# A change to a kernel

A Trainium2 kernel in Tile. Each change is traced through the code before it is run; then its result is given, and at the end why.

## The inputs

From the reference program:

~~~python
D_MODEL = 1024
BATCH = 1
SEQ = 512
DEPTH = 1
HEAD_DIM = 64
SB_HEADS = 8
DIL_PAIRS = ((128, 1), (512, 4), (2048, 16))
DIL_HEADS_PER_GROUP = 4
DIL_HEADS = DIL_HEADS_PER_GROUP * len(DIL_PAIRS)
SB_WIDTH = SB_HEADS * HEAD_DIM
DIL_WIDTH = DIL_HEADS * HEAD_DIM
DIL_OUT_WIDTH = DIL_HEADS_PER_GROUP * HEAD_DIM
IN_WIDTH = 3 * SB_WIDTH + 3 * DIL_WIDTH + 2 * D_MODEL
D_FF = ((8 * D_MODEL + 3 * 256 - 1) // (3 * 256)) * 256
Q_BLOCK = 128
RMS_EPS = 1e-6
ALIBI_MAX_BIAS = 8.0
SPLITS = tuple(int(c) for c in np.cumsum([SB_WIDTH, SB_WIDTH, SB_WIDTH, DIL_WIDTH, DIL_WIDTH, DIL_WIDTH, D_MODEL]))
kernel_name = "hybrid_stickbreak_dilated_gated"
_drawn_inputs = setup_inputs
def setup_inputs(seed: int = 0) -> dict:
    key = jax.random.key(seed)
    ks = jax.random.split(key, 11)
    f32 = jnp.float32
    def nrm(k, shape, fan_in):
        return jax.random.normal(k, shape, f32) * (fan_in ** -0.5)
    return {
        "x": jax.random.normal(ks[0], (BATCH, SEQ, D_MODEL), f32),
        "norm_mix_g": 1.0 + 0.01 * jax.random.normal(ks[1], (DEPTH, D_MODEL), f32),
        "w_in": nrm(ks[2], (DEPTH, D_MODEL, IN_WIDTH), D_MODEL),
        "w_sb_up": nrm(ks[3], (DEPTH, SB_WIDTH, D_MODEL), SB_WIDTH),
        "w_dil_up": nrm(ks[4], (DEPTH, DIL_OUT_WIDTH, D_MODEL), DIL_OUT_WIDTH),
        "w_out": nrm(ks[5], (DEPTH, D_MODEL, D_MODEL), D_MODEL),
        "norm_ffn_g": 1.0 + 0.01 * jax.random.normal(ks[6], (DEPTH, D_MODEL), f32),
        "w_ffn_in": nrm(ks[7], (DEPTH, D_MODEL, 2 * D_FF), D_MODEL),
        "w_ffn_out": nrm(ks[8], (DEPTH, D_FF, D_MODEL), D_FF),
        "norm_final_g": 1.0 + 0.01 * jax.random.normal(ks[9], (D_MODEL,), f32),
    }
def setup_inputs(seed=0):
    import zlib
    import numpy as np
    out = dict(_drawn_inputs(seed))
    spreads = {}
    factors = {'norm_mix_g': 8.0, 'norm_ffn_g': 7.821, 'norm_final_g': 5.701}
    for name, (base, spread) in spreads.items():
        noise = np.random.default_rng([zlib.crc32(name.encode()), seed]).standard_normal(out[name].shape)
        drawn = base * np.exp(spread * noise) if base else spread * noise
        out[name] = __import__('jax').numpy.asarray(drawn.astype(out[name].dtype))
    for name, factor in factors.items():
        out[name] = (out[name] * factor).astype(out[name].dtype)
    return out
~~~

## The kernel

This version passes the check below.

~~~python
import math
from contextlib import ExitStack, nullcontext
import concourse.bass as bass
import concourse.bass_isa as bass_isa
import concourse.tile as tile
from concourse import mybir
from concourse._compat import with_exitstack
from concourse.masks import make_identity
F32 = mybir.dt.float32
F32R = mybir.dt.float32r
BF16 = mybir.dt.bfloat16
AF = mybir.ActivationFunctionType
ALU = mybir.AluOpType
P = 128
S = 512
D = 1024
KD = D // P
DFF = 2816
KF = DFF // P
EPS = 1e-6
NEG = -(2.0 ** 100)
NOSYNC = mybir.DependencyInfo(mybir.DependencyClass.NoSync, mybir.DependencyReason.SCHED_ONLY)
BANKS = {"proj": 2, "att": 3}
RAW, NQ, N4, N2, NS = 3, 16, 9, 6, 4
@with_exitstack
def trunk_kernel(ctx, tc, xT, gains, w_in, w_up, w_o, w_f, w_d, bias, out):
    nc = tc.nc
    V, A, G, T = nc.vector, nc.scalar, nc.gpsimd, nc.tensor
    cp = ctx.enter_context(tc.tile_pool(name="cp", bufs=1))
    wp = ctx.enter_context(tc.tile_pool(name="wp", bufs=3))
    xp = ctx.enter_context(tc.tile_pool(name="xp", bufs=1))
    pp = ctx.enter_context(tc.tile_pool(name="pp", bufs=2, space=bass.MemoryType.PSUM))
    def pair(name):
        return pp.tile([P, 2, S], F32, tag="att", name=name, bufs=BANKS["att"])
    def bank(tag, name):
        if tag == "proj":
            return pp.tile([P, S], F32, tag=tag, name=name, bufs=BANKS[tag])
        return pair(name)[:, 0, :]
    warm = cp.tile([P, P], BF16)
    V.memset(warm, 0.0)
    pw = bank("proj", "warm")
    for _ in range(9):
        T.matmul(pw, warm, warm.unsqueeze(1).to_broadcast([P, 4, P]), start=True, stop=True)
    A.preload_act_table_set("natural_log_exp_and_others")
    chunks = []
    def add_chunks(ap, n, per):
        for i in range(n):
            chunks.append((ap[i], per))
    add_chunks(w_in, 46, 1024)
    add_chunks(w_up, 8, 768)
    add_chunks(w_o, 8, 1024)
    add_chunks(w_f, 44, 1024)
    for f in range(KD):
        for o, n in ((0, 1024), (1024, 1024), (2048, 768)):
            chunks.append((w_d[f][:, o:o + n], n))
    raws, parts = {}, {}
    state = {"dma": 0, "split": 0}
    def dma_chunk(i):
        ap, n = chunks[i]
        r = wp.tile([P, 1024], F32, tag="raw", name=f"raw{i}", bufs=RAW)
        nc.sync.dma_start(out=r[:, :n], in_=ap)
        raws[i] = r
    def split_chunk(i):
        n = chunks[i][1]
        r = raws.pop(i)
        hi = wp.tile([P, 1024], F32R, tag="whi", name=f"whi{i}")
        lo = wp.tile([P, 1024], F32R, tag="wlo", name=f"wlo{i}")
        A.copy(hi[:, :n], r[:, :n])
        V.tensor_tensor(out=lo[:, :n], in0=r[:, :n], in1=hi[:, :n].bitcast(F32), op=ALU.subtract)
        parts[i] = (hi, lo)
    def weights(i, ahead=2):
        with tc.high_priority() if i > 4 else nullcontext():
            while state["split"] <= min(i + ahead, len(chunks) - 1):
                j = state["split"]
                while state["dma"] <= min(j + 2, len(chunks) - 1):
                    dma_chunk(state["dma"])
                    state["dma"] += 1
                split_chunk(j)
                state["split"] += 1
        return parts[i]
    def mm3(ps, shi, slo, mhi, mlo, first, last):
        T.matmul(ps, shi, mhi, start=first, stop=False)
        T.matmul(ps, shi, mlo, start=False, stop=False)
        T.matmul(ps, slo, mhi, start=False, stop=last)
    def split_to(hi, lo, src):
        A.copy(hi, src)
        V.tensor_tensor(out=lo, in0=src, in1=hi.bitcast(F32), op=ALU.subtract)
    xh, xl = [], []
    sqp = ctx.enter_context(tc.tile_pool(name="sqp", bufs=2))
    gt = cp.tile([P, 24], F32)
    nc.gpsimd.dma_start(out=gt, in_=gains)
    def norm_split(k, x, gcol, hi, lo):
        g = gt[:, gcol + k:gcol + k + 1]
        i = A.mul(hi, x, g)
        V.scalar_tensor_tensor(out=lo, in0=x, scalar=g, in1=hi.bitcast(F32), op0=ALU.mult, op1=ALU.subtract)
        return i
    def norm_square(k, x, acc, name):
        sq = acc if k == 0 else sqp.tile([P, S], F32, tag="sq", name=f"sq{name}_{k}")
        A.activation(sq, x, AF.Square)
        if k:
            G.tensor_tensor(out=acc, in0=acc, in1=sq, op=ALU.add)
    attp = tc.tile_pool(name="attp", bufs=1)
    ap_ = attp.__enter__()
    def wide(name, dt=F32):
        return ap_.tile([P, 2, S], dt, tag="t4", name=name, bufs=N4)
    def small(name, dt=F32):
        return ap_.tile([P, S], dt, tag="t2", name=name, bufs=N2)
    acc1 = cp.tile([P, S], F32, tag="acc", name="acc1")
    for i in range(2):
        raws[i] = wp.tile([P, 1024], F32, tag="raw", name=f"raw{i}", bufs=RAW)
        parts[i] = tuple(wp.tile([P, 1024], F32R, tag=f"w{t}", name=f"w{t}{i}") for t in ("hi", "lo"))
    state.update(dma=2, split=2)
    xw = []
    for k in range(KD):
        if k % 2 == 0:
            cs = slice(k * P, (k + 2) * P)
            for i in range(2):
                nc.sync.dma_start(out=raws[i][:, cs], in_=w_in[i][:, cs])
                if i == 0:
                    xw.append(wide(f"x{k // 2}"))
                    nc.sync.dma_start(out=xw[-1][:, 0, :], in_=xT[k])
        else:
            nc.sync.dma_start(out=xw[-1][:, 1, :], in_=xT[k])
    for k in range(KD):
        cs = slice(k * P, (k + 2) * P)
        if k % 2 == 0:
            split_to(parts[0][0][:, cs], parts[0][1][:, cs], raws[0][:, cs])
        hi = xp.tile([P, S], F32R, tag=f"xh{k}", name=f"xh{k}")
        lo = xp.tile([P, S], F32R, tag=f"xl{k}", name=f"xl{k}")
        last_split = norm_split(k, xw[k // 2][:, k % 2, :], 0, hi, lo)
        if k % 2 == 0:
            split_to(parts[1][0][:, cs], parts[1][1][:, cs], raws[1][:, cs])
        xh.append(hi)
        xl.append(lo)
    with tc.high_priority():
        for x in xw:
            i = A.activation(x, x, AF.Square)
            tc.add_manual_dep(i.ins, last_split.ins.name, NOSYNC, reason="issue order")
        V.tensor_tensor(out=xw[0], in0=xw[0], in1=xw[1], op=ALU.add)
        V.tensor_tensor(out=xw[2], in0=xw[2], in1=xw[3], op=ALU.add)
        V.tensor_tensor(out=xw[0], in0=xw[0], in1=xw[2], op=ALU.add)
        V.tensor_tensor(out=acc1, in0=xw[0][:, 0, :], in1=xw[0][:, 1, :], op=ALU.add)
    ident = cp.tile([P, P], F32)
    make_identity(nc, ident)
    idb = cp.tile([P, P], BF16)
    V.tensor_copy(idb, ident)
    ones = cp.tile([P, P], F32)
    G.memset(ones, 1.0)
    mh = cp.tile([P, 8], F32)
    G.memset(mh, -0.5)
    tri0 = small("tri0")[:, :P]
    G.memset(tri0, -1.0)
    G.affine_select(out=tri0, in_=tri0, pattern=[[-1, P]], compare_op=ALU.is_ge, fill=0.0, base=0, channel_multiplier=1)
    tri = cp.tile([P, P], F32R)
    V.tensor_copy(tri, tri0)
    mask0 = small("mask0")[:, :2 * P].rearrange("p (a b) -> p a b", a=2)
    G.memset(mask0, NEG)
    G.affine_select(out=mask0, in_=mask0, pattern=[[0, 2], [-1, P]], compare_op=ALU.is_ge, fill=0.0, base=0, channel_multiplier=1)
    mask = cp.tile([P, 2, P], BF16)
    V.tensor_copy(mask, mask0)
    def blk(t, kind, c):
        if kind == 0:
            return t[:, c * P:(c + 1) * P]
        return t.rearrange("p (i c) -> p c i", c=4)[:, c, :]
    def row_factors(acc, sq, n, name, ps=None):
        if ps is None:
            ps = bank("att", f"ss{name}")
        for t in (acc, sq):
            for j in range(n if t is not None else 0):
                T.matmul(ps[:, j:j + 1], blk(t, j // 4, j % 4), ones[:, 0:1], start=t is acc and j == 0,
                         stop=t is sq or sq is None, skip_group_check=True)
        ms = cp.tile([P, 8], F32, tag="ms", name=f"ms{name}")
        V.tensor_scalar(out=ms[:, :n], in0=ps[:, :n], scalar1=1.0 / D, scalar2=EPS, op0=ALU.mult, op1=ALU.add)
        r = cp.tile([P, 8], F32, tag="r", name=f"r{name}")
        G.tensor_tensor(out=r[:, :n], in0=ms[:, :n], in1=mh[:, :n], op=ALU.pow)
        return r
    def broadcast_rows(r, c0, n, name, ps=None):
        dg = sqp.tile([P, S], F32, tag="sq", name=f"dg{name}")
        for c in range(n):
            d = dg[:, c * P:(c + 1) * P]
            if c % 2:
                A.mul(d, ident, r[:, c:c + 1])
            else:
                V.tensor_scalar_mul(d, ident, r[:, c:c + 1])
        if ps is None:
            ps = bank("att", f"rb{name}")
        T.matmul(ps[:, :n * P], ones, dg[:, :n * P], start=True, stop=True)
        return ps
    ticks, steps = [0], []
    free = [0] * BANKS["att"]
    def can_take():
        return min(free) <= ticks[0]
    def take(name):
        assert can_take()
        free.remove(min(free))
        free.append(1 << 30)
        return pair(name)
    def give(after):
        free.remove(1 << 30)
        free.append(ticks[0] + after)
    def start(gen, after=0):
        steps.append([ticks[0] + after, gen])
    def tick(n=1):
        ticks[0] += n
        for s in list(steps):
            if (s[0]() if callable(s[0]) else ticks[0] >= s[0]):
                try:
                    w = next(s[1])
                    s[0] = w if callable(w) else ticks[0] + w
                except StopIteration:
                    steps.remove(s)
    rows = {}
    def row_steps():
        p = take("rows")
        with tc.high_priority():
            rows["r1"] = row_factors(acc1, None, 8, "1", p[:, 0, :])
        yield 7
        give(3)
        with tc.high_priority():
            rbp = broadcast_rows(rows["r1"], 0, 4, "1", p[:, 1, :])
            rows["rb"] = cp.tile([P, S], F32, tag="rb", name="rb1")
            V.tensor_copy(rows["rb"], rbp)
    ci = [0]
    def next_weights(ahead=2):
        w = weights(ci[0], ahead)
        ci[0] += 1
        return w
    def product(ps, mh_, ml_, w, nk, first=True, last=True, k0=0, between={}):
        hi, lo = w
        for k in range(nk):
            cs = slice(k * P, (k + 1) * P)
            mm3(ps, hi[:, cs], lo[:, cs], mh_[k0 + k], ml_[k0 + k], first and k == 0, last and k == nk - 1)
            tick()
            if k in between:
                with tc.high_priority():
                    between[k]()
    def proj_feature(name, scale=None, ps=None, blocks=False):
        if ps is None:
            ps = bank("proj", f"pj{name}")
            product(ps, xh, xl, next_weights(), KD)
        rb = rows["rb"]
        o = ap_.tile([P, S], F32, tag="qk", name=name, bufs=NQ)
        view = (lambda t, out=False: t.rearrange("p (c i) -> p i c" if out else "p (i c) -> p i c", c=4)) if blocks else (lambda t, out=False: t)
        with tc.high_priority():
            if scale is None:
                V.tensor_tensor(out=view(o, True), in0=view(ps), in1=view(rb), op=ALU.mult)
            else:
                V.scalar_tensor_tensor(out=view(o, True), in0=view(ps), scalar=scale, in1=view(rb), op0=ALU.mult, op1=ALU.mult)
        return o
    def proj_token(name, kind, wide_, pairs=0):
        v = ap_.tile([P, 4, wide_], F32, tag=name, name=name)
        nk = 1024 // wide_
        if wide_ == 512:
            banks = []
            for i in range(pairs):
                while not can_take():
                    tick()
                p = take(f"pv{name}{i}")
                banks += [p[:, 0, :], p[:, 1, :]]
            banks += [bank("proj", f"pv{name}{c}") for c in range(len(banks), 4)]
            order = [(j, c) for j in range(KD // nk) for c in range(4)]
            w = {}
        else:
            w = {0: next_weights(), 1: next_weights(1)}
            order = [(j, c) for c in range(4) for j in range(KD // nk)]
            banks = {}
        for j, c in order:
            if j not in w:
                w[j] = next_weights()
            if c not in banks if wide_ != 512 else False:
                banks[c] = bank("proj", f"pv{name}{c}")
            ps = banks[c][:, :wide_]
            whi, wlo = w[j]
            for i in range(nk):
                k = j * nk + i
                cs = slice(i * wide_, (i + 1) * wide_)
                mm3(ps, blk(xh[k], kind, c), blk(xl[k], kind, c), whi[:, cs], wlo[:, cs], k == 0, k == KD - 1)
                tick()
            if j == KD // nk - 1:
                with tc.high_priority():
                    A.mul(v[:, c, :], ps, rows["r1"][:, 4 * kind + c:4 * kind + c + 1])
        for i in range(pairs if wide_ == 512 else 0):
            give(4)
        return v
    o_hi, o_lo = {}, {}
    def split_out(i, name, src):
        if i < 4:
            hi = ap_.tile([P, S], F32R, tag=f"oh{name}", name=f"oh{name}")
            lo = ap_.tile([P, S], F32R, tag=f"ol{name}", name=f"ol{name}")
        else:
            hi, lo = (ap_.tile([P, S], F32R, tag="st", name=f"o{t}{name}", bufs=NS) for t in "hl")
        split_to(hi, lo, src)
        o_hi[i], o_lo[i] = hi, lo
    hs = [slice(0, 64), slice(64, 128)]
    def sb_pair(n, q, k, v, hb, done):
        def scores(name, parts):
            ps = take(f"z{n}{name}")
            for i, (a, o) in enumerate(parts):
                for h in range(2):
                    T.matmul(ps[:, h, o:o + S - a * P], k[hs[h], a * P:(a + 1) * P], q[hs[h], a * P:], start=i == 0, stop=False, skip_group_check=True)
            for h in range(2):
                diag = ps[:, h, :].rearrange("p (a b) -> p a b", b=P)
                diag = diag[:, 0:4:3, :] if len(parts) == 2 else diag[:, 0:1, :]
                T.matmul(diag, idb, mask[:, :len(parts)], start=False, stop=False, skip_group_check=True)
            return ps
        def breaks(name, ps, w):
            new = wide if w == S else lambda nm, dt=F32: small(nm, dt).rearrange("p (h q) -> p h q", h=2)
            ps = ps[:, :, :w]
            t, hi, lo = new(f"t{n}{name}"), new(f"h{n}{name}", F32R), new(f"l{n}{name}", F32R)
            A.activation(t, ps, AF.Abs)
            A.activation(t, t, AF.Exp, scale=-1.0)
            A.activation(t, t, AF.Ln, bias=1.0)
            V.scalar_tensor_tensor(out=t, in0=ps, scalar=0.0, in1=t, op0=ALU.max, op1=ALU.add)
            split_to(hi, lo, t)
            return ps, t, hi, lo, lambda: new(f"e{n}{name}")
        def weigh(ps, t, hi, lo, new):
            for m in (hi, lo):
                for h in range(2):
                    T.matmul(ps[:, h, :], tri, m[:, h, :], start=False, stop=m is lo, skip_group_check=True)
            e = new()
            A.activation(e, ps, AF.Exp)
            return e
        def side(o, lhs, rhs, first):
            for h in range(2):
                T.matmul(o[hs[h]], lhs(h), rhs[:, h, :], start=first, stop=False, skip_group_check=True)
        yield can_take
        bx = breaks("x", scores("x", [(1, 0), (3, 384)]), S)
        t0 = ticks[0]
        yield 2
        yield can_take
        by = breaks("y", scores("y", [(2, 0)]), 256)
        yield 2
        yield can_take
        bz = breaks("z", scores("z", [(0, 0)]), S)
        t1 = ticks[0]
        yield max(14 - (t1 - t0), 1)
        ex = weigh(*bx)
        give(4)
        yield max(t1 + 14 - ticks[0], 3)
        ey = weigh(*by)
        give(4)
        yield 4
        ez = weigh(*bz)
        give(4)
        val = lambda a: lambda h: v()[:, a, (hb + h) * 64:(hb + h + 1) * 64]
        one = lambda h: ones[:, :64]
        yield lambda: v() is not None
        yield can_take
        pb = take(f"b{n}")
        side(pb[:, 1, 0:384], one, bx[1][:, :, 0:384], True)
        side(pb[:, 1, 384:512], one, bx[1][:, :, 384:512], False)
        side(pb[:, 0, 256:512], one, by[1], True)
        f = wide(f"f{n}").rearrange("p a b -> p (a b)")[:, 256:1024]
        A.activation(f, pb.rearrange("p a b -> p (a b)")[:, 256:1024], AF.Exp, scale=-1.0)
        side(pb[:, 0, 0:256], val(2), ey, False)
        done.append(n)
        yield 3
        yield can_take
        pa = take(f"a{n}")
        side(pa[:, 1, 0:384], val(1), ex[:, :, 0:384], True)
        side(pa[:, 1, 384:512], val(3), ex[:, :, 384:512], False)
        side(pa[:, 0, :], val(0), ez, True)
        o = small(f"o{n}")
        A.copy(o[:, :P], pa[:, 0, :P])
        V.tensor_tensor(out=o[:, P:], in0=pa[:, 0, P:], in1=f[:, 256:640], op=ALU.mult)
        V.tensor_tensor(out=o[:, P:], in0=pa[:, 1, 0:384], in1=o[:, P:], op=ALU.add)
        V.tensor_tensor(out=o[:, 256:], in0=o[:, 256:], in1=f[:, 0:256], op=ALU.mult)
        V.tensor_tensor(out=o[:, 256:], in0=pb[:, 0, 0:256], in1=o[:, 256:], op=ALU.add)
        V.tensor_tensor(out=o[:, 384:], in0=o[:, 384:], in1=f[:, 640:768], op=ALU.mult)
        V.tensor_tensor(out=o[:, 384:], in0=pa[:, 1, 384:512], in1=o[:, 384:], op=ALU.add)
        give(6)
        give(6)
        split_out(n, f"s{n}", o)
    def by_token(t):
        return t.rearrange("p h (c i) -> p h i c", c=4)
    def by_block(t):
        return t.rearrange("p h (i c) -> p h i c", c=4)
    def dil_pair(n, q, k, v):
        cb = [slice(c * P, (c + 1) * P) for c in range(4)]
        tl = [None] * 4
        for g in (1, 2, 0, 3):
            yield can_take
            ps = take(f"d{n}{g}")
            gq, c0 = g % 3, g // 3
            for c in range(c0, 4):
                for h in range(2):
                    T.matmul(ps[:, h, cb[c]], k[gq][hs[h], cb[c - c0]], q[gq][hs[h], cb[c]], start=True, stop=True)
            tl[g] = wide(f"p{n}{g}")
            vt = lambda y: y[:, :, c0 * P:].rearrange("p h (c i) -> p h c i", i=P)
            V.tensor_tensor(out=vt(tl[g]), in0=vt(ps), in1=bt[:, 2 * n:2 * n + 2, g, :].unsqueeze(2).to_broadcast([P, 2, 4 - c0, P]), op=ALU.add)
            give(5)
            yield 4
        t0, t1, t2, t3 = tl
        m, mb = wide(f"m{n}"), wide(f"mb{n}")
        V.tensor_tensor(out=mb, in0=t1, in1=t2, op=ALU.max)
        V.tensor_tensor(out=by_block(m), in0=by_block(t0), in1=by_token(mb), op=ALU.max)
        V.tensor_tensor(out=m[:, :, P:], in0=m[:, :, P:], in1=t3[:, :, P:], op=ALU.max)
        flat = lambda y: y.rearrange("p h s -> p (h s)")
        G.partition_all_reduce(flat(mb), flat(m), P, bass_isa.ReduceOp.max)
        for g in (1, 2, 0, 3):
            t = tl[g]
            if g in (1, 2):
                V.tensor_tensor(out=by_token(t), in0=by_token(t), in1=by_block(mb), op=ALU.subtract)
                A.activation(t, t, AF.Exp)
            else:
                s = slice(P * (g // 3), S)
                V.tensor_tensor(out=t[:, :, s], in0=t[:, :, s], in1=mb[:, :, s], op=ALU.subtract)
                A.activation(t[:, :, s], t[:, :, s], AF.Exp)
        V.tensor_tensor(out=m, in0=t1, in1=t2, op=ALU.add)
        V.tensor_tensor(out=by_block(mb), in0=by_block(t0), in1=by_token(m), op=ALU.add)
        V.tensor_tensor(out=mb[:, :, P:], in0=mb[:, :, P:], in1=t3[:, :, P:], op=ALU.add)
        yield 36
        yield lambda: v() is not None
        yield can_take
        pn = take(f"n{n}")
        for g in (1, 2, 0, 3):
            o = pn[:, int(g in (1, 2)), :]
            for c in range(g // 3, 4):
                for h in range(2):
                    cl = (2 * n + h) * 64
                    T.matmul(o[hs[h], cb[c]], v()[g % 3][:, c - g // 3, cl:cl + 64], tl[g][hs_all, h, cb[c]],
                             start=g < 2 and c == 0, stop=g > 1 and c == 3, skip_group_check=True)
        yield can_take
        pl = take(f"dl{n}")[:, 0, :]
        for h in range(2):
            T.matmul(pl[hs[h]], ones[:, :64], mb[:, h, :], start=True, stop=True)
        rl, nb = small(f"rl{n}"), small(f"nb{n}")
        A.copy(nb, pn[:, 1, :])
        V.reciprocal(rl, pl)
        nt = small(f"nt{n}")
        one = lambda t: t.unsqueeze(1)
        V.tensor_tensor(out=by_block(one(nt)), in0=by_block(one(pn[:, 0, :])), in1=by_token(one(nb)), op=ALU.add)
        V.tensor_tensor(out=rl, in0=nt, in1=rl, op=ALU.mult)
        give(6)
        give(6)
        split_out(4 + n, f"d{n}", rl)
    hs_all = slice(0, P)
    vals = {}
    done = []
    bt = None
    def sb_all():
        for n in range(4):
            yield lambda: f"k{n}" in vals
            yield 4
            yield from sb_pair(n, vals[f"q{n}"], vals[f"k{n}"], lambda: vals.get("vs"), 2 * n, done)
    def dil_all():
        nonlocal bt
        yield lambda: len(done) == 4
        bt = ap_.tile([P, 4, 512], F32, tag="vs", name="bt").rearrange("p a (b c) -> p a b c", b=4)
        nc.gpsimd.dma_start(out=bt.rearrange("p a b c -> p (a b c)"), in_=bias)
        yield 12
        for n in range(2):
            yield lambda: f"dk{n}2" in vals
            yield 4
            yield from dil_pair(n, [vals[f"dq{n}{g}"] for g in range(3)], [vals[f"dk{n}{g}"] for g in range(3)], lambda: vals.get("vd"))
    def project(n):
        vals[f"q{n}"] = proj_feature(f"sq{n}", 0.125)
        vals[f"k{n}"] = proj_feature(f"sk{n}")
    def project_dil(n):
        for g in range(3):
            vals[f"dq{n}{g}"] = proj_feature(f"dq{g}{n}", 0.125, blocks=g > 0)
            vals[f"dk{n}{g}"] = proj_feature(f"dk{g}{n}", blocks=g > 0)
    pf = take("first")
    first = [pf[:, i, :] for i in range(2)]
    w = [next_weights(1 - i) for i in range(2)]
    for j in range(KD):
        for i in range(2):
            cs = slice(j * P, (j + 1) * P)
            mm3(first[i], w[i][0][:, cs], w[i][1][:, cs], xh[j], xl[j], j == 0, j == KD - 1)
    def first_steps():
        yield from row_steps()
        give(3)
        vals["q0"] = proj_feature("sq0", 0.125, first[0])
        vals["k0"] = proj_feature("sk0", None, first[1])
    start(first_steps(), 10)
    start(sb_all())
    start(dil_all())
    vals["vs"] = proj_token("vs", 0, 512, 1)
    project(1)
    project(2)
    project_dil(0)
    project(3)
    vd = [proj_token("vd0", 0, 256)]
    v12 = proj_token("vd12", 1, 512, 1)
    vals["vd"] = vd + [v12[:, :, 0:256], v12[:, :, 256:512]]
    project_dil(1)
    gs, gd = [], []
    for f in range(KD):
        gs.append(proj_feature(f"gs{f}"))
        gd.append(proj_feature(f"gd{f}"))
    while steps:
        tick()
    mhi, mlo = [], []
    for f in range(KD):
        whi, wlo = next_weights()
        pu = pair(f"up{f}")
        p1, p2 = pu[:, 0, :], pu[:, 1, :]
        product(p1, o_hi, o_lo, (whi, wlo), 4)
        product(p2, o_hi, o_lo, (whi[:, 512:], wlo[:, 512:]), 2, k0=4)
        A.activation(gs[f], gs[f], AF.Sigmoid)
        A.activation(gd[f], gd[f], AF.Sigmoid)
        V.tensor_tensor(out=gs[f], in0=p1, in1=gs[f], op=ALU.mult)
        V.tensor_tensor(out=gd[f], in0=p2, in1=gd[f], op=ALU.mult)
        V.tensor_tensor(out=gs[f], in0=gs[f], in1=gd[f], op=ALU.add)
        hi = xp.tile([P, S], F32R, tag=f"xh{f}", name=f"mh{f}")
        lo = xp.tile([P, S], F32R, tag=f"xl{f}", name=f"ml{f}")
        split_to(hi, lo, gs[f])
        mhi.append(hi)
        mlo.append(lo)
    attp.__exit__(None, None, None)
    fp = ctx.enter_context(tc.tile_pool(name="fp", bufs=1))
    x2, uh, ul = [], [], []
    acc2 = cp.tile([P, S], F32, tag="acc", name="acc2")
    xall = fp.tile([P, KD, S], F32)
    for f in range(KD):
        x = xall[:, f, :]
        nc.gpsimd.dma_start(out=x, in_=xT[f])
        ps = bank("proj", f"po{f}")
        product(ps, mhi, mlo, next_weights(), KD)
        V.tensor_tensor(out=x, in0=ps, in1=x, op=ALU.add)
        hi = fp.tile([P, S], F32R, tag=f"uh{f}", name=f"uh{f}")
        lo = fp.tile([P, S], F32R, tag=f"ul{f}", name=f"ul{f}")
        norm_split(f, x, 8, hi, lo)
        norm_square(f, x, acc2, "2")
        x2.append(x)
        uh.append(hi)
        ul.append(lo)
    def row_sums():
        rows["r2"] = row_factors(acc2, None, 4, "2")
    def row_spread():
        rows["rb2"] = cp.tile([P, S], F32, tag="rb", name="rb2")
        V.tensor_copy(rows["rb2"], broadcast_rows(rows["r2"], 0, 4, "2"))
    hh, hl = [], []
    for i in range(KF):
        pf = pair(f"pf{i}")
        with tc.manual_schedule(engines={mybir.EngineType.PE}) if i == 0 else nullcontext():
            product(pf[:, 0, :], uh, ul, next_weights(), KD)
            product(pf[:, 1, :], uh, ul, next_weights(), KD, between={} if i else {0: row_sums, 6: row_spread})
        rb2 = rows["rb2"]
        ab = fp.tile([P, 2, S], F32, tag="fab", name=f"fab{i}", bufs=2)
        V.tensor_tensor(out=ab, in0=pf, in1=rb2.unsqueeze(1).to_broadcast([P, 2, S]), op=ALU.mult)
        a = ab[:, 0, :]
        A.activation(a, a, AF.Silu)
        V.tensor_tensor(out=a, in0=a, in1=ab[:, 1, :], op=ALU.mult)
        if i < KD:
            hi = xp.tile([P, S], F32R, tag=f"xh{i}", name=f"hh{i}")
            lo = xp.tile([P, S], F32R, tag=f"xl{i}", name=f"hl{i}")
        else:
            hi = fp.tile([P, S], F32R, tag=f"hh{i}", name=f"hh{i}")
            lo = fp.tile([P, S], F32R, tag=f"hl{i}", name=f"hl{i}")
        split_to(hi, lo, a)
        hh.append(hi)
        hl.append(lo)
    acc3 = cp.tile([P, S], F32, tag="acc", name="acc3")
    def finish_block(f, ps, cs):
        x = x2[f][:, cs]
        V.tensor_tensor(out=x, in0=ps[:, cs], in1=x, op=ALU.add)
        if f < KD - 1:
            sq = acc3 if f == 0 else sqp.tile([P, S], F32, tag="sq", name=f"sq3_{f}")
            A.activation(sq, x, AF.Square)
            if f:
                G.tensor_tensor(out=acc3, in0=acc3, in1=sq, op=ALU.add)
        else:
            A.activation(lsq[:, cs], x, AF.Square)
        A.mul(x, x, gt[:, 16 + f:17 + f])
    for f in range(KD - 1):
        ps = bank("proj", f"pd{f}")
        for j, nk in ((0, 8), (8, 8), (16, 6)):
            product(ps, hh, hl, next_weights(), nk, j == 0, j == 16, k0=j)
        finish_block(f, ps, slice(0, S))
    ws = [next_weights(2 - j) for j in range(3)]
    lsq = sqp.tile([P, S], F32, tag="sq", name="lsq")
    hs = S // 2
    def scale_rows(half, rb3, parts):
        cs = slice(half * hs, (half + 1) * hs)
        if half:
            rs3 = sqp.tile([P, S], F32, tag="sq", name="rs3")[:, :hs]
            A.copy(rs3, rb3)
        for eng, f, n in parts:
            y = xall[:, f:f + n, cs]
            if eng is G:
                for j in range(n):
                    G.tensor_tensor(out=y[:, j], in0=y[:, j], in1=rs3, op=ALU.mult)
                continue
            V.tensor_tensor(out=y, in0=y, in1=rb3.unsqueeze(1).to_broadcast([P, n, hs]), op=ALU.mult)
        for i, (_, f, n) in enumerate(parts):
            (nc.scalar if half and i % 2 else nc.sync).dma_start(out=out[half, :, f:f + n, :], in_=xall[:, f:f + n, cs])
    def half_sums(half):
        cs = slice(half * hs, (half + 1) * hs)
        rows[half] = row_factors(acc3[:, cs], lsq[:, cs], 2, f"3{half}")
    def half_spread(half):
        return broadcast_rows(rows[half], 0, 2, f"3{half}")[:, :hs]
    def first_half():
        scale_rows(0, half_spread(0), [(V, 0, 2), (V, 2, 2), (V, 4, 2), (V, 6, 2)])
    order = tc.manual_schedule(engines={mybir.EngineType.PE})
    order.__enter__()
    for half in range(2):
        cs = slice(half * hs, (half + 1) * hs)
        ps = bank("proj", f"pd7{half}")
        for w, j, nk in zip(ws, (0, 8, 16), (8, 8, 6)):
            product(ps[:, cs], [t[:, cs] for t in hh], [t[:, cs] for t in hl], w, nk, j == 0, j == 16, k0=j,
                    between={0: {5: lambda: half_sums(0)}, 8: {6: first_half}}.get(j, {}) if half else {})
        finish_block(KD - 1, ps, cs)
    pw = bank("proj", "warm2")
    for _ in range(4):
        T.matmul(pw, warm, warm.unsqueeze(1).to_broadcast([P, 4, P]), start=True, stop=True)
    half_sums(1)
    scale_rows(1, half_spread(1), [(V, 0, 1), (V, 1, 2), (V, 3, 2), (G, 6, 2), (V, 5, 1)])
    order.__exit__(None, None, None)
def _layout(inputs, np):
    def feature(w, cols):
        k = w.shape[0] // P
        return w[:, cols].reshape(k, P, P).transpose(1, 0, 2).reshape(P, k * P)
    def token(w, wide):
        n = D * wide // (P * 1024)
        return list(w.reshape(n, D // (P * n), P, wide).transpose(0, 2, 1, 3).reshape(n, P, 1024))
    def fb(c0, i):
        return slice(c0 + i * P, c0 + (i + 1) * P)
    w = inputs["w_in"][0]
    ch = []
    def sb(n):
        return [feature(w, fb(0, n)), feature(w, fb(512, n))]
    def dil(n):
        return [feature(w, fb(c, 2 * g + n)) for g in range(3) for c in (1536, 2304)]
    ch += sb(0) + token(w[:, 1024:1536], 512) + sb(1) + sb(2) + dil(0) + sb(3)
    ch += token(w[:, 3072:3328], 256) + token(w[:, 3328:3840], 512) + dil(1)
    for f in range(KD):
        ch.append(feature(w, fb(3840, f)))
        ch.append(feature(w, fb(4864, f)))
    wf, wd = inputs["w_ffn_in"][0], inputs["w_ffn_out"][0]
    fch = []
    for i in range(KF):
        fch.append(feature(wf, fb(0, i)))
        fch.append(feature(wf, fb(DFF, i)))
    up = [np.concatenate([feature(inputs["w_sb_up"][0], fb(0, f)), feature(inputs["w_dil_up"][0], fb(0, f))], axis=1) for f in range(KD)]
    gains = [inputs[n].reshape(KD, P).transpose(1, 0) for n in ("norm_mix_g", "norm_ffn_g", "norm_final_g")]
    return {
        "in_xT_dram": inputs["x"][0].transpose(1, 0).reshape(KD, P, S),
        "in_gains_dram": np.concatenate(gains, axis=1),
        "in_w_in_dram": np.stack(ch),
        "in_w_up_dram": np.stack(up),
        "in_w_out_dram": np.stack([feature(inputs["w_out"][0], fb(0, f)) for f in range(KD)]),
        "in_w_ffn_in_dram": np.stack(fch),
        "in_w_ffn_out_dram": np.stack([feature(wd, fb(0, f)) for f in range(KD)]),
    }
def _alibi(np):
    slopes = np.exp2(-8.0 * np.arange(1, 13, dtype=np.float32) / np.float32(12)).astype(np.float32)
    kk, qq = np.arange(P)[:, None], np.arange(P)[None, :]
    t = np.zeros((P, 4, 4, P), np.float32)
    for h in range(4):
        same = (kk % 4) == (qq % 4)
        cases = [
            (slopes[h], qq - kk, qq >= kk, 1),
            (slopes[4 + h], qq - kk, qq >= kk, 4),
            (slopes[8 + h], qq // 4 - kk // 4, same & (qq >= kk), 16),
            (slopes[h], P + qq - kk, kk >= qq, 1),
        ]
        for g, (sl, dist, ok, dil) in enumerate(cases):
            t[:, h, g, :] = np.where(ok, -(sl * (dist * dil).astype(np.float32)), np.float32(-1e30))
    return t.reshape(P, 16 * P)
def kernel(**inputs):
    import numpy as np
    import concourse.bacc as bacc
    from concourse.bass_utils import run_bass_kernel_spmd
    inputs = {n: np.asarray(a) for n, a in inputs.items()}
    arrays = {n: np.ascontiguousarray(a) for n, a in _layout(inputs, np).items()}
    arrays["in_bias_dram"] = _alibi(np)
    nc = bacc.Bacc("TRN2", target_bir_lowering=False, num_devices=1)
    args = [nc.dram_tensor(n, a.shape, mybir.dt.from_np(a.dtype), kind="ExternalInput").ap() for n, a in arrays.items()]
    args.append(nc.dram_tensor("out_0_dram", (2, P, KD, S // 2), F32, kind="ExternalOutput").ap())
    with tile.TileContext(nc, schedule_with_timeline_sim=True) as tc:
        trunk_kernel(tc, *args)
    r = run_bass_kernel_spmd(nc, [arrays], core_ids=[0])
    got = r.results[0]["out_0_dram"]
    return np.ascontiguousarray(got.transpose(0, 3, 2, 1)).reshape(1, S, D)
~~~

## The check

Each version is built for the chip and then run in the instruction-level simulator with its race detector on. The run must end, and the outputs must be finite and agree with the reference within bounds. A version can fail by a data race, a semaphore race, a deadlock, NaN or inf, wrong values, a read of memory that it has not written, or a refusal by the build. The simulator fills memory that was never written with NaN and refuses most reads of bytes that still belong to an earlier tile. Tile gives a tile its slot at its first write; tiles of one tag take their slots in the order in which the code first writes them, while other ready work may be reordered; a deadlock over slots is found when the kernel is built.

## Change 1, to the kernel above

~~~diff
--- before.py
+++ after.py
@@ -22,6 +22,17 @@
 NOSYNC = mybir.DependencyInfo(mybir.DependencyClass.NoSync, mybir.DependencyReason.SCHED_ONLY)
 BANKS = {"proj": 2, "att": 3}
 RAW, NQ, N4, N2, NS = 3, 16, 9, 6, 4
+HALVES = [0, 4, 1, 5, 2, 6, 3, 7]
+PARTS = [range(0, 6), range(6, 12), range(12, 18), range(18, 22)]
+FFN = []
+for _i in range(KF):
+    FFN.append(("in", _i))
+    if _i >= 6:
+        _p, _j = divmod(_i - 6, 6)
+        _n = [1, 1, 1, 1, 2, 2][_j] if _p < 2 else 2
+        _done = sum(1 for _s in FFN if _s[0] == "out" and _s[1] == _p)
+        FFN += [("out", _p, _f) for _f in range(_done, _done + _n)]
+FFN += [("out", 3, _f) for _f in range(KD)]
 @with_exitstack
 def trunk_kernel(ctx, tc, xT, gains, w_in, w_up, w_o, w_f, w_d, bias, out):
     nc = tc.nc
@@ -45,34 +56,60 @@
     chunks = []
     def add_chunks(ap, n, per):
         for i in range(n):
-            chunks.append((ap[i], per))
+            chunks.append(("plain", ap[i], per))
     add_chunks(w_in, 46, 1024)
     add_chunks(w_up, 8, 768)
-    add_chunks(w_o, 8, 1024)
-    add_chunks(w_f, 44, 1024)
-    for f in range(KD):
-        for o, n in ((0, 1024), (1024, 1024), (2048, 768)):
-            chunks.append((w_d[f][:, o:o + n], n))
+    for f in HALVES:
+        chunks.append(("plain", w_o[f], 1024))
+    for step in FFN:
+        if step[0] == "in":
+            i = step[1]
+            chunks += [("A1", w_f[2 * i], 1024), ("S23", w_f[2 * i + 1], 1024), ("S1", None, 1024), ("S4", None, 512)]
+        else:
+            _, p, f = step
+            chunks.append(("plain", w_d[f][:, PARTS[p][0] * P:PARTS[p][-1] * P + P], len(PARTS[p]) * P))
     raws, parts = {}, {}
     state = {"dma": 0, "split": 0}
     def dma_chunk(i):
-        ap, n = chunks[i]
-        r = wp.tile([P, 1024], F32, tag="raw", name=f"raw{i}", bufs=RAW)
-        nc.sync.dma_start(out=r[:, :n], in_=ap)
+        kind, ap, n = chunks[i]
+        if kind == "S23":
+            r = fpool[0].tile([P, 3, S], F32, tag="rawu", name=f"rawu{i}", bufs=2)
+            nc.sync.dma_start(out=r[:, 1:3, :].rearrange("p a n -> p (a n)"), in_=ap)
+        elif ap is not None:
+            r = wp.tile([P, 1024], F32, tag="raw", name=f"raw{i}", bufs=RAW)
+            nc.sync.dma_start(out=r[:, :n], in_=ap)
+        else:
+            return
         raws[i] = r
     def split_chunk(i):
-        n = chunks[i][1]
-        r = raws.pop(i)
+        kind, _, n = chunks[i]
         hi = wp.tile([P, 1024], F32R, tag="whi", name=f"whi{i}")
         lo = wp.tile([P, 1024], F32R, tag="wlo", name=f"wlo{i}")
-        A.copy(hi[:, :n], r[:, :n])
-        V.tensor_tensor(out=lo[:, :n], in0=r[:, :n], in1=hi[:, :n].bitcast(F32), op=ALU.subtract)
         parts[i] = (hi, lo)
+        hi, lo = hi[:, :n], lo[:, :n]
+        if kind == "plain":
+            r = raws.pop(i)[:, :n]
+        elif kind == "A1":
+            r = raws[i]
+        elif kind == "S23":
+            u = raws[i]
+            V.tensor_tensor(out=u[:, 0, :], in0=u[:, 1, :], in1=u[:, 2, :], op=ALU.add)
+            r = raws["S23"] = fpool[0].tile([P, 2, S], F32, tag="s23", name=f"s23{i}", bufs=1)
+            V.tensor_tensor(out=r, in0=u[:, 0:2, :], in1=raws[i - 1][:, :S].unsqueeze(1).to_broadcast([P, 2, S]), op=ALU.add)
+        elif kind == "S1":
+            r = raws.pop(i - 1)[:, 0:3:2, :]
+        else:
+            r = fpool[0].tile([P, S], F32, tag="s4", name=f"s4{i}", bufs=1)
+            V.tensor_tensor(out=r, in0=raws["S23"][:, 0, :], in1=raws.pop(i - 3)[:, S:], op=ALU.add)
+        if kind in ("S23", "S1"):
+            hi, lo = (t.rearrange("p (a n) -> p a n", a=2) for t in (hi, lo))
+        A.copy(hi, r)
+        V.tensor_tensor(out=lo, in0=r, in1=hi.bitcast(F32), op=ALU.subtract)
     def weights(i, ahead=2):
         with tc.high_priority() if i > 4 else nullcontext():
             while state["split"] <= min(i + ahead, len(chunks) - 1):
                 j = state["split"]
-                while state["dma"] <= min(j + 2, len(chunks) - 1):
+                while state["dma"] <= min(j + (2 if chunks[j][0] == "plain" else 4), len(chunks) - 1):
                     dma_chunk(state["dma"])
                     state["dma"] += 1
                 split_chunk(j)
@@ -87,6 +124,7 @@
         V.tensor_tensor(out=lo, in0=src, in1=hi.bitcast(F32), op=ALU.subtract)
     xh, xl = [], []
     sqp = ctx.enter_context(tc.tile_pool(name="sqp", bufs=2))
+    fpool = [None]
     gt = cp.tile([P, 24], F32)
     nc.gpsimd.dma_start(out=gt, in_=gains)
     def norm_split(k, x, gcol, hi, lo):
@@ -162,7 +200,7 @@
         if kind == 0:
             return t[:, c * P:(c + 1) * P]
         return t.rearrange("p (i c) -> p c i", c=4)[:, c, :]
-    def row_factors(acc, sq, n, name, ps=None):
+    def row_factors(acc, sq, n, name, ps=None, eps=None):
         if ps is None:
             ps = bank("att", f"ss{name}")
         for t in (acc, sq):
@@ -170,7 +208,13 @@
                 T.matmul(ps[:, j:j + 1], blk(t, j // 4, j % 4), ones[:, 0:1], start=t is acc and j == 0,
                          stop=t is sq or sq is None, skip_group_check=True)
         ms = cp.tile([P, 8], F32, tag="ms", name=f"ms{name}")
-        V.tensor_scalar(out=ms[:, :n], in0=ps[:, :n], scalar1=1.0 / D, scalar2=EPS, op0=ALU.mult, op1=ALU.add)
+        if eps is None:
+            V.tensor_scalar(out=ms[:, :n], in0=ps[:, :n], scalar1=1.0 / D, scalar2=EPS, op0=ALU.mult, op1=ALU.add)
+        else:
+            V.scalar_tensor_tensor(out=ms[:, :n], in0=ps[:, :n], scalar=1.0 / D, in1=eps, op0=ALU.mult, op1=ALU.add)
+        if name == "2":
+            rows["eps"] = cp.tile([P, 4], F32, tag="eps", name="eps")
+            V.tensor_scalar_mul(rows["eps"], ms[:, :4], EPS)
         r = cp.tile([P, 8], F32, tag="r", name=f"r{name}")
         G.tensor_tensor(out=r[:, :n], in0=ms[:, :n], in1=mh[:, :n], op=ALU.pow)
         return r
@@ -509,68 +553,139 @@
         mlo.append(lo)
     attp.__exit__(None, None, None)
     fp = ctx.enter_context(tc.tile_pool(name="fp", bufs=1))
-    x2, uh, ul = [], [], []
+    fpool[0] = fp
+    hs = S // 2
     acc2 = cp.tile([P, S], F32, tag="acc", name="acc2")
     xall = fp.tile([P, KD, S], F32)
-    for f in range(KD):
+    fh, fl = [], []
+    B11, B21, T3, V2, U1, T4, B22 = range(7)
+    def forms(j):
+        raw = fp.tile([P, 7, hs], F32, tag="form", name=f"form{j}")
+        b12 = fp.tile([P, hs], F32, tag="b12", name=f"b12{j}")
+        hi = fp.tile([P, 7, hs], F32R, tag=f"fh{j}", name=f"fh{j}")
+        lo = fp.tile([P, 7, hs], F32R, tag=f"fl{j}", name=f"fl{j}")
+        for o, k, c in ((raw[:, B11, :], j, 0), (raw[:, B21, :], j + 4, 0), (raw[:, B22, :], j + 4, hs), (b12, j, hs)):
+            A.mul(o, xall[:, k, c:c + hs], gt[:, 8 + k:9 + k])
+        split_to(hi[:, 0:2, :], lo[:, 0:2, :], raw[:, 0:2, :])
+        V.tensor_tensor(out=raw[:, T3, :], in0=raw[:, B22, :], in1=b12, op=ALU.subtract)
+        V.tensor_tensor(out=raw[:, U1, :], in0=raw[:, B11, :], in1=b12, op=ALU.subtract)
+        V.scalar_tensor_tensor(out=raw[:, V2, :], in0=raw[:, B22, :], scalar=-1.0, in1=raw[:, U1, :], op0=ALU.mult, op1=ALU.subtract)
+        V.scalar_tensor_tensor(out=raw[:, T4, :], in0=raw[:, V2, :], scalar=-1.0, in1=raw[:, B21, :], op0=ALU.mult, op1=ALU.subtract)
+        split_to(hi[:, 2:, :], lo[:, 2:, :], raw[:, 2:, :])
+        fh.append(hi)
+        fl.append(lo)
+    for f in HALVES:
         x = xall[:, f, :]
         nc.gpsimd.dma_start(out=x, in_=xT[f])
         ps = bank("proj", f"po{f}")
         product(ps, mhi, mlo, next_weights(), KD)
-        V.tensor_tensor(out=x, in0=ps, in1=x, op=ALU.add)
-        hi = fp.tile([P, S], F32R, tag=f"uh{f}", name=f"uh{f}")
-        lo = fp.tile([P, S], F32R, tag=f"ul{f}", name=f"ul{f}")
-        norm_split(f, x, 8, hi, lo)
+        with tc.high_priority():
+            V.tensor_tensor(out=x, in0=ps, in1=x, op=ALU.add)
         norm_square(f, x, acc2, "2")
-        x2.append(x)
-        uh.append(hi)
-        ul.append(lo)
+        if f >= 4:
+            forms(f - 4)
     def row_sums():
         rows["r2"] = row_factors(acc2, None, 4, "2")
     def row_spread():
         rows["rb2"] = cp.tile([P, S], F32, tag="rb", name="rb2")
         V.tensor_copy(rows["rb2"], broadcast_rows(rows["r2"], 0, 4, "2"))
-    hh, hl = [], []
-    for i in range(KF):
+    def scale_residual():
+        inv = sqp.tile([P, S], F32, tag="sq", name="inv")
+        V.reciprocal(inv, rows["rb2"])
+        for f in range(0, KD, 2):
+            V.tensor_tensor(out=xall[:, f:f + 2, :], in0=xall[:, f:f + 2, :], in1=inv.unsqueeze(1).to_broadcast([P, 2, S]), op=ALU.mult)
+    hh, hl = {}, {}
+    def hidden(i):
         pf = pair(f"pf{i}")
-        with tc.manual_schedule(engines={mybir.EngineType.PE}) if i == 0 else nullcontext():
-            product(pf[:, 0, :], uh, ul, next_weights(), KD)
-            product(pf[:, 1, :], uh, ul, next_weights(), KD, between={} if i else {0: row_sums, 6: row_spread})
+        pa, psum, pr = pf[:, 0, :hs], pf[:, 1, :hs], pf[:, 1, hs:]
+        w = {}
+        def times(ps, unit, half, form, ks=range(4), first=False, last=False):
+            hi, lo = w[unit]
+            for k in ks:
+                cs = slice(half * S + k * P, half * S + (k + 1) * P)
+                xhi, xlo = fh[k][:, form, :], fl[k][:, form, :]
+                T.matmul(ps, hi[:, cs], xhi, start=first and k == 0, stop=False, skip_group_check=True)
+                T.matmul(ps, hi[:, cs], xlo, start=False, stop=False, skip_group_check=True)
+                T.matmul(ps, lo[:, cs], xhi, start=False, stop=last and k == 3, skip_group_check=True)
+        def kept(ps, name):
+            t = fp.tile([P, hs], F32, tag=f"kept{name}", name=f"{name}{i}")
+            with tc.high_priority():
+                A.copy(t, ps)
+            return t
+        w[0] = next_weights()
+        if i == 0:
+            w[1] = next_weights()
+            times(pa, 0, 0, B11, range(3), first=True)
+            times(psum, 0, 1, B21, range(3), first=True)
+            times(pr, 1, 1, T3, range(3))
+            times(pa, 0, 0, B11, [3])
+            q1 = kept(pa, "q1")
+            times(psum, 0, 1, B21, [3], last=True)
+            times(pr, 1, 1, T3, [3])
+            q7 = kept(pr, "q7")
+            times(pa, 1, 0, V2)
+            wv = kept(pa, "wv")
+            with tc.high_priority():
+                row_sums()
+        else:
+            times(pa, 0, 0, B11, first=True)
+            q1 = kept(pa, "q1")
+            times(psum, 0, 1, B21, first=True, last=True)
+            w[1] = next_weights()
+            times(pa, 1, 0, V2)
+            wv = kept(pa, "wv")
+            times(pr, 1, 1, T3)
+            q7 = kept(pr, "q7")
+        w[2] = next_weights()
+        if i == 0:
+            times(pr, 2, 1, T4, last=True)
+            times(pa, 2, 0, U1)
+            yv = kept(pa, "yv")
+            with tc.high_priority():
+                row_spread()
+        else:
+            times(pa, 2, 0, U1)
+            yv = kept(pa, "yv")
+            times(pr, 2, 1, T4, last=True)
+        w[3] = next_weights()
+        times(pa, 3, 0, B22, last=True)
+        g = fp.tile([P, S], F32, tag="g", name=f"g{i}", bufs=2)
+        u = fp.tile([P, S], F32, tag="u", name=f"u{i}", bufs=2)
         rb2 = rows["rb2"]
-        ab = fp.tile([P, 2, S], F32, tag="fab", name=f"fab{i}", bufs=2)
-        V.tensor_tensor(out=ab, in0=pf, in1=rb2.unsqueeze(1).to_broadcast([P, 2, S]), op=ALU.mult)
-        a = ab[:, 0, :]
-        A.activation(a, a, AF.Silu)
-        V.tensor_tensor(out=a, in0=a, in1=ab[:, 1, :], op=ALU.mult)
-        if i < KD:
-            hi = xp.tile([P, S], F32R, tag=f"xh{i}", name=f"hh{i}")
-            lo = xp.tile([P, S], F32R, tag=f"xl{i}", name=f"hl{i}")
-        else:
-            hi = fp.tile([P, S], F32R, tag=f"hh{i}", name=f"hh{i}")
-            lo = fp.tile([P, S], F32R, tag=f"hl{i}", name=f"hl{i}")
-        split_to(hi, lo, a)
-        hh.append(hi)
-        hl.append(lo)
+        V.tensor_tensor(out=g[:, :hs], in0=psum, in1=q1, op=ALU.add)
+        V.tensor_tensor(out=g[:, :hs], in0=g[:, :hs], in1=rb2[:, :hs], op=ALU.mult)
+        V.scalar_tensor_tensor(out=u[:, hs:], in0=q7, scalar=-1.0, in1=yv, op0=ALU.mult, op1=ALU.subtract)
+        V.scalar_tensor_tensor(out=u[:, :hs], in0=pr, scalar=-1.0, in1=wv, op0=ALU.mult, op1=ALU.subtract)
+        V.tensor_tensor(out=g[:, hs:], in0=pa, in1=rb2[:, hs:], op=ALU.mult)
+        A.activation(g, g, AF.Silu)
+        V.tensor_tensor(out=g, in0=g, in1=u, op=ALU.mult)
+        n = i % 12
+        if n < KD:
+            hi = xp.tile([P, S], F32R, tag=f"xh{n}", name=f"hh{i}")
+            lo = xp.tile([P, S], F32R, tag=f"xl{n}", name=f"hl{i}")
+        else:
+            hi = fp.tile([P, S], F32R, tag=f"hh{n}", name=f"hh{i}")
+            lo = fp.tile([P, S], F32R, tag=f"hl{n}", name=f"hl{i}")
+        split_to(hi, lo, g)
+        hh[i], hl[i] = hi, lo
     acc3 = cp.tile([P, S], F32, tag="acc", name="acc3")
-    def finish_block(f, ps, cs):
-        x = x2[f][:, cs]
-        V.tensor_tensor(out=x, in0=ps[:, cs], in1=x, op=ALU.add)
+    lsq = fp.tile([P, S], F32, tag="lsq", name="lsq")
+    def down(f, p, w, cs=slice(0, S)):
+        ps = bank("proj", f"pd{p}{f}")[:, cs]
+        ks = PARTS[p]
+        product(ps, [hh[k][:, cs] for k in ks], [hl[k][:, cs] for k in ks], w, len(ks))
+        x = xall[:, f, cs]
+        V.tensor_tensor(out=x, in0=ps, in1=x, op=ALU.add)
+        if p < 3:
+            return
         if f < KD - 1:
             sq = acc3 if f == 0 else sqp.tile([P, S], F32, tag="sq", name=f"sq3_{f}")
-            A.activation(sq, x, AF.Square)
+            A.activation(sq[:, cs], x, AF.Square)
             if f:
-                G.tensor_tensor(out=acc3, in0=acc3, in1=sq, op=ALU.add)
+                G.tensor_tensor(out=acc3[:, cs], in0=acc3[:, cs], in1=sq[:, cs], op=ALU.add)
         else:
             A.activation(lsq[:, cs], x, AF.Square)
         A.mul(x, x, gt[:, 16 + f:17 + f])
-    for f in range(KD - 1):
-        ps = bank("proj", f"pd{f}")
-        for j, nk in ((0, 8), (8, 8), (16, 6)):
-            product(ps, hh, hl, next_weights(), nk, j == 0, j == 16, k0=j)
-        finish_block(f, ps, slice(0, S))
-    ws = [next_weights(2 - j) for j in range(3)]
-    lsq = sqp.tile([P, S], F32, tag="sq", name="lsq")
-    hs = S // 2
     def scale_rows(half, rb3, parts):
         cs = slice(half * hs, (half + 1) * hs)
         if half:
@@ -587,20 +702,26 @@
             (nc.scalar if half and i % 2 else nc.sync).dma_start(out=out[half, :, f:f + n, :], in_=xall[:, f:f + n, cs])
     def half_sums(half):
         cs = slice(half * hs, (half + 1) * hs)
-        rows[half] = row_factors(acc3[:, cs], lsq[:, cs], 2, f"3{half}")
+        rows[half] = row_factors(acc3[:, cs], lsq[:, cs], 2, f"3{half}", eps=rows["eps"][:, 2 * half:2 * half + 2])
     def half_spread(half):
         return broadcast_rows(rows[half], 0, 2, f"3{half}")[:, :hs]
-    def first_half():
-        scale_rows(0, half_spread(0), [(V, 0, 2), (V, 2, 2), (V, 4, 2), (V, 6, 2)])
     order = tc.manual_schedule(engines={mybir.EngineType.PE})
     order.__enter__()
+    for step in FFN:
+        if step[0] == "in":
+            hidden(step[1])
+            if step[1] == 1:
+                scale_residual()
+        elif step[1] < 3 or step[2] < 4:
+            down(step[2], step[1], next_weights())
+    ws = [next_weights(3 - j) for j in range(4)]
     for half in range(2):
-        cs = slice(half * hs, (half + 1) * hs)
-        ps = bank("proj", f"pd7{half}")
-        for w, j, nk in zip(ws, (0, 8, 16), (8, 8, 6)):
-            product(ps[:, cs], [t[:, cs] for t in hh], [t[:, cs] for t in hl], w, nk, j == 0, j == 16, k0=j,
-                    between={0: {5: lambda: half_sums(0)}, 8: {6: first_half}}.get(j, {}) if half else {})
-        finish_block(KD - 1, ps, cs)
+        for f in range(4, KD):
+            down(f, 3, ws[f - 4], slice(half * hs, (half + 1) * hs))
+            if half and f == 4:
+                half_sums(0)
+            if half and f == 6:
+                scale_rows(0, half_spread(0), [(V, 0, 2), (V, 2, 2), (V, 4, 2), (V, 6, 2)])
     pw = bank("proj", "warm2")
     for _ in range(4):
         T.matmul(pw, warm, warm.unsqueeze(1).to_broadcast([P, 4, P]), start=True, stop=True)
~~~

### Trace

1. Hunks in order.
   - Constants: `HALVES`, `PARTS` and `FFN`, a schedule of "in" and "out" steps.
   - Chunk list: kinds plain, A1, S23, S1 and S4. `dma_chunk` and `split_chunk` follow the kinds, with new tags `rawu` (2), `s23` (1) and `s4` (1) in `fp`. The look-ahead for DMA becomes 2 or 4.
   - `fpool`, set once `fp` opens.
   - `row_factors`: `eps` operand and a tile `eps`.
   - w_o loop: order `HALVES`, `forms` with tags `form`, `b12`, `fh{j}`, `fl{j}`.
   - `hidden`, a seven-product form over one `pair`; `scale_residual`; `down` by parts; tags `hh8..11`, `kept*`, `g`, `u`, `lsq`.
   - Tail: one PE manual schedule over all FFN steps, with `ws` for the last four output chunks.

2. Schedule by hand. `_i`=0..5 emit only "in". `_i`=6: p=0, one out (f=0); 7, 8, 9 one each; 10 and 11 two each: 8 outs. `_i`=12..17 give the 8 of p=1. `_i`=18..21 give 2 each, 8 of p=2. Then the 8 of p=3. Every out of part p comes after its hidden blocks (part 0 needs 0..5, the first out follows hidden(6)). Tiles use n=i%12: hh[12] takes hh[0]'s tag after part 0 ends at i=11, and hh[18] takes hh[6]'s after part 1 ends at i=17. No live block is lost.

3. Is the algebra right? Unit 0 is [A11|A12]. Unit 1 is [A11+A21+A22 | A11+A21], from `u[:, 0:2, :]` plus A11. Unit 2, `[:, 0:3:2, :]`, is [A21+A22 | A22]. Unit 3 is A12 plus unit 1's first half. Forms: U1=B11-B12, V2=-B22-B11+B12, T4=-V2-B21, T3=B22-B12. `pa` runs A11·B11, then the V2 product, then U1, then S4·B22: this is the gate's second half. `psum`+q1 is its first half. For up, -(q7+yv) and -(pr+wv) are the Winograd results with the A2 sign flipped. All four blocks agree.

4. Is the missing `rb2` on `u` a fault? `scale_residual` divides x by rb2 after hidden(1), before the first out at i=6, so the whole stream is divided by rb2. The final norm then needs EPS divided by rb2 squared, which is `ms[:, :4]` times EPS; columns `2 * half:2 * half + 2` fit the token blocks. The result is scale invariant.

5. PSUM bits. `pr` has no `start`, and shares its bank with `psum`, whose first matmul has `start=first and k == 0`. The Trainium skill says that clears the whole bank's bits, so `pr` at other columns overwrites first. In hidden(0) `psum` also starts before `pr`. `pa` is alone in its bank. The reads by `kept` fall between groups and are ordered by the tile dependencies.

6. DMA look-ahead, two-out case: A1(d), S23, S1, S4, plain d+4, d+5, A1 at d+6. Splitting S1 issues d+6 into A1(d)'s raw slot, which S4's add still reads. That add needs no DMA queued behind d+6 (rawu of d+1 has landed), so the queue resumes. `fpool[0]` is set before S23 (chunk 63) is requested, as the up loop reaches only chunk 57.

7. Space, in bytes per partition.
   - cp: 6880 (acc and rb 2048 each, the rest small, eps padded to 32).
   - wp: 36864. xp: 32768. sqp: 4096.
   - fp: xall 16384, form 7168, b12 1024, fh/fl 57344, rawu 12288, s23 4096, s4 2048, kept 4096, g and u 8192, hh/hl 16384, lsq 2048; sum 131072.
   - Total 211680, against about 208 KiB, the usable size the Trainium skill's SBUF page gives. It fits, by about 1,200.

8. Weight slots in hidden. `whi` and `wlo` have the pool's `bufs=3`. In hidden(0) `w[1] = next_weights()` comes before unit 0's matmuls and traces the split of chunk c+3 into chunk c's slot. Unit 0's matmuls need only chunk c and the forms, and PE reaches them without chunk c+3, so the copy just waits. `w[2]` comes after units 0 and 1 are used; its split c+4 takes c+1's slot. Unit 3, which needs c+3, is issued after all of unit 0. No cycle.

9. Weight slots in the tail: `ws = [next_weights(3 - j) for j in range(4)]`. Let the last four chunks be e, e+1, e+2, e+3 (p=3, f=4..7). j=0 requests splits up to e+3; later j add nothing. So four `whi` tiles and four `wlo` tiles are wanted over three slots. Can e+3 get a slot in time?
   - Slots go in turn: e, e+1, e+2 occupy the three, and e+3 needs one of them released.
   - A release follows every access of the tile. The loop `for half in range(2): for f in range(4, KD): down(f, 3, ws[f - 4], ...)` reads e, e+1, e+2 in half 0 and again in half 1.
   - Half 0, f=7 reads e+3. Its matmuls stand on PE before half 1, f=4, which is the last reader of e.
   - PE is inside `order = tc.manual_schedule(engines={mybir.EngineType.PE})`, entered before the FFN loop, so the half-1 matmuls cannot be moved ahead.

   So the copy into e+3's `whi` waits for e's release, that for half 1's f=4 matmuls, those for half 0's f=7 matmuls, and those for e+3. The cycle closes. The old code had three chunks, `next_weights(2 - j)` over 3, which fit three slots; here the count is four and `wp` is still `bufs=3`.

10. Could another slot serve e+3? Both tags have no own `bufs` in `split_chunk`; chunks before e hold none beyond those three in rotation. Nothing frees one between.

11. Remaining places: `scale_rows` and the output DMAs keep their operands; `lsq` halves are written by `down(7, 3, ...)` before `half_sums` reads them; `acc3[:, cs]` for half 0 is complete after f=6 of half 0. No GpSimd operand is in PSUM.

12. Weighing: algebra, PSUM bits and reuse of hidden blocks hold, and the space fits narrowly. The four-over-three slots with fixed PE order is certain on every schedule and is met when the kernel is built. Forecast: a deadlock over the weight slots in the last part.

Verdict before the run: it deadlocks (chance of passing: 4 in 100).

### Result

The version deadlocked.

~~~text
DeadlockException: Deadlock detected!
Tile whi181_6617 (needed by I-6619, InstTensorCopy from kernel.py::106) is waiting for a slot of tag 'whi' of pool 'wp' (bufs=3); all of that tag's slots are held by whi178_6567, whi179_6591, whi180_6613.
If the tiles on a line above must be live at the same time, raise bufs= for their tag or give some of them another tag.
  line 792, in kernel: with tile.TileContext(nc, schedule_with_timeline_sim=True) as tc:
~~~

## Trying a fix

Step 9 found this. whi181_6617 is e+3, and whi178_6567, whi179_6591 and whi180_6613 are e, e+1 and e+2, held over bufs=3. `wlo` has the same excess. A repair must supply one more hi/lo pair within about 1,200 spare bytes; the dead `form` slot supplies it and keeps the half order.

~~~diff
--- before.py
+++ after.py
@@ -84,6 +84,10 @@
     def split_chunk(i):
         kind, _, n = chunks[i]
-        hi = wp.tile([P, 1024], F32R, tag="whi", name=f"whi{i}")
-        lo = wp.tile([P, 1024], F32R, tag="wlo", name=f"wlo{i}")
+        if i == len(chunks) - 1:
+            both = fpool[0].tile([P, 2, S], F32R, tag="form", name=f"wlast{i}")
+            hi, lo = both[:, 0, :], both[:, 1, :]
+        else:
+            hi = wp.tile([P, 1024], F32R, tag="whi", name=f"whi{i}")
+            lo = wp.tile([P, 1024], F32R, tag="wlo", name=f"wlo{i}")
         parts[i] = (hi, lo)
         hi, lo = hi[:, :n], lo[:, :n]
~~~

The last chunk has 512 columns, so its hi and lo take 4096 bytes of the 7168-byte `form` slot. The last reader of that slot is `forms(3)`, long before, and three chunks remain for the three `whi` and `wlo` slots. The space total stays at 211680. The algebra, recounted, holds for all four blocks. What remains is a race or a precision bound in the seven-product form that the deadlock hid. Chance of passing: 82 in 100.

The patched version passed the check.

The pass confirms that the shortage of `whi` and `wlo` slots was the fault and that no race or wrong value stood behind it in the simulator; the patched version was not run on a chip. The patch cures the fault and adds no order between the halves. The statement that a repair must supply one more pair holds only while the half order is kept: reading each chunk for both halves before the next chunk would also fit three slots, but would give that order up. It gives up no part of the change; chunk 181 merely leaves the rotation of `wp`. The code shows no other place to mend.

## Why change 1 failed

The rule that decides the case comes from the message: a tile waits for a slot of its tag, and tiles that must be live together need as many slots or another tag. The counts come from the code.

Before the change, `next_weights(2 - j)` over three chunks kept exactly as many tiles live through both halves as the pool's `bufs=3` gives, so the same fixed order on PE was harmless.

On a chip. The build stops while the instructions are being ordered, so no program exists and nothing reaches a chip.

The trace in hindsight. Step 9 decided it, and the run of the failing version confirms it, together with step 10's claim, for the tag `whi`, that there is no further slot.

Step 5 is false in "The reads by `kept` fall between groups": `pa` has one start, at B11, and one stop, at B22, so `q1`, `wv` and `yv` are read inside one open group, and `q7` is read before `pr` stops. The Trainium skill's page on PSUM says that the hardware allows a synchronised read of a partial sum there, and the patched version, with the same reads, passed the check, so the conclusion stands.

The recounted space, 211680 bytes of about 208 KiB, agrees, and the patched version leaves it unchanged. Its pass supports steps 3 to 8 in the simulator. No second fault showed.

To carry over. When a fixed engine order uses a later tile of a tag before the last use of earlier tiles of that tag, those tiles are live together: count them against the `bufs` of the tag.
